# A change to a kernel

A Trainium2 kernel in raw Bass. Each change is traced through the code before it is run; then its result is given, and at the end why.

## The inputs

From the reference program:

~~~python
D_MODEL = 1024
BATCH = 1
SEQ = 512
DEPTH = 1
MOBA_HEADS = 8
MOBA_HEAD_DIM = 64
MOBA_BLOCK = 256
MOBA_TOPK = 3
MOBA_Q_CHUNK = 32
GLA_HEADS = 4
GLA_DK = D_MODEL // 2 // GLA_HEADS
GLA_DV = D_MODEL // GLA_HEADS
GLA_GATE_RANK = 16
GLA_GATE_TAU = 16.0
GLA_CHUNK = 64
T5_BUCKETS = 32
T5_MAX_DIST = 128
D_FF = 4 * D_MODEL
EPS = 1e-6
MOBA_WIDTH = MOBA_HEADS * MOBA_HEAD_DIM
GLA_K_WIDTH = GLA_HEADS * GLA_DK
GLA_V_WIDTH = GLA_HEADS * GLA_DV
IN_SPLIT_SIZES = (MOBA_WIDTH, MOBA_WIDTH, MOBA_WIDTH,
                  GLA_K_WIDTH, GLA_K_WIDTH, GLA_V_WIDTH, GLA_GATE_RANK, GLA_V_WIDTH,
                  D_MODEL, D_MODEL)
IN_SPLIT_POINTS = tuple(sum(IN_SPLIT_SIZES[:i + 1]) for i in range(len(IN_SPLIT_SIZES) - 1))
D_IN = sum(IN_SPLIT_SIZES)
DEPTH_2 = 2
FOX_HEADS = 8
FOX_HEAD_DIM = 64
FOX_WIDTH = FOX_HEADS * FOX_HEAD_DIM
RET_HEADS = 4
RET_HEAD_DIM = 128
RET_WIDTH = RET_HEADS * RET_HEAD_DIM
MIX_WIDTH = FOX_WIDTH + RET_WIDTH
D_FF_2 = 4 * D_MODEL
def setup_inputs(seed=0):
    out = dict(first_inputs(seed))
    for name, value in second_inputs(seed + 1).items():
        if name != "x":
            out[name + "_2"] = value
    return out
def setup_inputs(seed=0):
    import zlib
    import numpy as np
    out = dict(_drawn_inputs(seed))
    spreads = {}
    factors = {'moba_q_norm_g': 8.0,
     'moba_k_norm_g': 8.0,
     'gla_gate_bias': 3.581,
     'gla_out_norm_g': 3.25,
     'ret_gn_g_2': 8.0}
    for name, (base, spread) in spreads.items():
        noise = np.random.default_rng([zlib.crc32(name.encode()), seed]).standard_normal(out[name].shape)
        drawn = base * np.exp(spread * noise) if base else spread * noise
        out[name] = jnp.asarray(drawn.astype(out[name].dtype))
    for name, factor in factors.items():
        out[name] = (out[name] * factor).astype(out[name].dtype)
    return out
~~~

## The kernel

This version passes the check below. Parts that the changes do not touch are left out, as marked.

~~~python
from contextlib import ExitStack
import numpy as np
import concourse.bass as bass
from concourse import mybir
F32 = mybir.dt.float32
F32R = mybir.dt.float32r
BF16 = mybir.dt.bfloat16
U32 = mybir.dt.uint32
ALU = mybir.AluOpType
ACT = mybir.ActivationFunctionType
AX = mybir.AxisListType
KB = 1024
S = 512
# ... lines 14 to 38 left out
def flat(ws):
    out = []
    for w in ws:
# ... lines 42 to 45 left out
        else:
            out.append(w)
# ... lines 48 to 51 left out
class Queue:
    def __init__(self, sem):
        self.sem, self.ops, self.seen = sem, [], {}
    def op(self, fn, *waits, sem=None, inc=1, signal=True):
        need = {}
        for s, v in flat(waits):
            if v > self.seen.get(s, 0):
                need[s] = max(need.get(s, 0), v)
        self.seen.update(need)
        s = (sem or self.sem) if signal else None
        if s:
            s.n += inc
        self.ops.append((list(need.items()), fn, s, inc))
        return (s, s.n) if s else None
# ... lines 66 to 72 left out
def build(nc, xT, w_in, gate_up, w_bm, w_bg, w_out, w_up, w_down, w_in2, w_out2, w_ff1, w_ff2,
          consts, params, out, vrev, cneg):
    ctx = ExitStack()
    with ctx:
# ... lines 77 to 81 left out
        PE, V, A, G, SP = (Queue(sem(n)) for n in ("s_pe", "s_dve", "s_act", "s_pool", "s_sp"))
# ... lines 83 to 103 left out
        H = at("H", g0 + 12, [128, 8, S])
        ident, blk = cst[:, 0:128], cst[:, 128:256]
# ... lines 106 to 108 left out
        banks = [ctx.enter_context(nc.psum_tensor(f"ps{i}", [128, 512], F32)) for i in range(8)]
        free = [None] * 8
# ... lines 111 to 113 left out
        def slab(src, k0, k1, c0, c1, kind):
            v = src.rearrange("(k p) c -> p k c", p=128)[:, k0:k1, c0:c1]
# ... lines 116 to 120 left out
            slabs.append([(v, nk, ncol, 0)])
            for j, c in enumerate(cuts):
                pieces.append((n, 0, c, j == len(cuts) - 1))
        def pair_cols(src, j):
            v = src.rearrange("(k p) c -> p k c", p=128)
            n = len(slabs)
            slabs.append([(v[:, :, c:c + 128], 8, 128, o) for o, c in ((0, 128 * j), (1024, 512 + 128 * j))])
            pieces.append((n, 0, (0, 8, 0, 128), False))
            pieces.append((n, 1, (0, 8, 0, 128), True))
        def cols(src, c0, c1, k0=0, k1=8):
            for c in range(c0, c1, 256):
                slab(src, k0, k1, c, min(c + 256, c1), "T")
        def values(src, c0, c1):
            for c in range(c0, c1, 512):
                for k in (0, 4):
                    slab(src, k, k + 4, c, c + 512, "V")
# ... lines 137 to 183 left out
        def prepare(low=V):
# ... lines 185 to 190 left out
            src = stage[n % 2][:, o:o + nk * ncol].rearrange("p (k c) -> p k c", k=nk)[:, k0:k1, c0:c1]
            size = (k1 - k0) * (c1 - c0)
            m = c1 - c0
            if m <= 16:
                both = wh[i % 4][:, 0:8 * (32 + m)].rearrange("p (k c) -> p k c", k=8)
                hi, lo = both[:, :, 0:m], both[:, :, 32:32 + m]
            else:
                hi, lo = (w[i % 4][:, 0:size].rearrange("p (k c) -> p k c", k=k1 - k0) for w in (wh, wl))
            t_hi = A.op(lambda e: e.activation(hi, src, ACT.Copy), st_landed[n], w_free[i % 4], sem=s_whi)
            t_lo = low.op(lambda e: e.tensor_tensor(lo, src, hi.bitcast(F32), ALU.subtract),
                          st_landed[n], t_hi, w_free[i % 4], sem=s_wlo if low is V else None)
            if m <= 16:
                t_lo = [t_lo, V.op(lambda e: e.memset(both[:, :, m:32].bitcast(F32), 0.0), w_free[i % 4], sem=s_wlo)]
            w_tok[i] = (both if m <= 16 else hi, lo, t_hi, t_lo)
# ... lines 205 to 207 left out
        def piece(ahead=3):
            i = state["use"]
            state["use"] += 1
            while state["prep"] < min(i + ahead, len(pieces)):
                prepare()
            return i, w_tok[i]
        class Act:
            def __init__(self, hi, lo):
                self.hi, self.lo, self.t, self.free = hi, lo, [None] * 8, None
        P, Q = Act(Phi, Plo), Act(Qhi, Qlo)
        def product(o, w, k, c, x, kx, first, last, *waits, tok=slice(0, S), t_x=None):
            hi, lo, t_hi, t_lo = w
            PE.op(lambda e: e.matmul(o, hi[:, k, c], x.hi[:, kx, tok], start=first, stop=False),
                  t_hi, t_x or x.t[kx], list(waits), signal=False)
            PE.op(lambda e: e.matmul(o, hi[:, k, c], x.lo[:, kx, tok], start=False, stop=False), signal=False)
            return PE.op(lambda e: e.matmul(o, lo[:, k, c], x.hi[:, kx, tok], start=False, stop=last),
# ... lines 224 to 240 left out
        def gemm_thin(x, dst, wait):
# ... lines 242 to 244 left out
            for k in range(8):
                for v in (x.hi, x.lo):
                    last = k == 7 and v is x.lo
                    t = PE.op(lambda e, k=k, v=v, last=last: e.matmul(
                        banks[b][0:n, :], w[:, k, :], v[:, k, :], start=(k == 0 and v is x.hi), stop=last),
# ... lines 250 to 269 left out
        def gemm_tok(x, evac):
            for q in range(4):
                i, (hi, lo, t_hi, t_lo) = piece()
                for b in range(4):
                    for k in range(2):
# ... lines 275 to 277 left out
                        PE.op(lambda e, k=k, kk=kk, sl=sl, o=o, hi=hi: e.matmul(o, x.hi[:, kk, sl], hi[:, k, :],
                                                                                start=(kk == 0), stop=False),
                              t_hi, x.t[kk], free[b] if kk == 0 else None, signal=False)
                        PE.op(lambda e, k=k, kk=kk, sl=sl, o=o, hi=hi: e.matmul(o, x.lo[:, kk, sl], hi[:, k, :],
                                                                                start=False, stop=False), signal=False)
                        t = PE.op(lambda e, k=k, kk=kk, sl=sl, o=o, lo=lo: e.matmul(o, x.hi[:, kk, sl], lo[:, k, :],
# ... lines 284 to 292 left out
        def step_background():
            while background:
# ... lines 295 to 297 left out
                except StopIteration:
                    background.pop(0)
        pending = []
        def after_ticks(n, f):
            pending.append([n, f])
        def tick():
# ... lines 304 to 309 left out
            while pace[1] >= 1.0:
                pace[1] -= 1.0
                step_background()
        def later(*what):
            for f in what:
                for _ in range(3):
                    yield
                f()
        def spaced(what, n):
            for f in what:
                for _ in range(n):
                    yield
                f()
        def finish_background():
            while background:
                step_background()
        def split(x, k, src, t_src, sc=None, after=None):
            hi, lo = x.hi[:, k, :], x.lo[:, k, :]
            if sc is None:
                t1 = A.op(lambda e: e.activation(hi, src, ACT.Copy), t_src, x.free, after)
                t2 = V.op(lambda e: e.tensor_tensor(lo, src, hi.bitcast(F32), ALU.subtract), t1, t_src, x.free, after)
            else:
                t1 = A.op(lambda e: e.activation(hi, src, ACT.Copy, scale=sc), t_src, x.free, after)
                t2 = V.op(lambda e: e.scalar_tensor_tensor(out=lo, in0=src, scalar=sc, in1=hi.bitcast(F32),
                                                           op0=ALU.mult, op1=ALU.subtract), t1, t_src, x.free, after)
            x.t[k] = [t1, t2]
            return [t1, t2]
# ... lines 337 to 362 left out
        sq = [at("sq0", g0 + 80, [128, S]), at("sq1", g0 + 82, [128, S])]
        sq_free, rb_free = [None, None], [None]
        t_acc = None
        for k in range(8):
            split(P, k, H[:, k, :], [t_x[k // 2], t_prm], prm[:, V_G1 + k:V_G1 + k + 1])
            t_s = A.op(lambda e, k=k: e.activation(sq[k % 2][:, :], H[:, k, :], ACT.Square), t_x[k // 2], sq_free[k % 2])
            if k == 0:
                t_acc = V.op(lambda e: e.tensor_copy(accq[:, :], sq[0][:, :]), t_s, done(PE))
            else:
                t_acc = V.op(lambda e, k=k: e.tensor_tensor(accq[:, :], accq[:, :], sq[k % 2][:, :], ALU.add),
                             t_s, t_acc)
            sq_free[k % 2] = t_acc
# ... lines 375 to 378 left out
        t_const = [c9, t_prm, t_cst]
        def rms_scale(t_acc, rb_use=None):
            t_m = PE.op(lambda e: e.matmul(banks[4][:, :], onec[:, :], accq[:, :], start=True, stop=True),
                        t_acc, free[4], t_const)
            t = A.op(lambda e: e.activation(tB[:, :], banks[4][:, :], ACT.Ln, bias=epsc), t_m, rb_free[0], t_const)
# ... lines 384 to 388 left out
        def first_scale():
            rms_scale(t_acc)
            for i in range(4):
                t_m = PE.op(lambda e, i=i: e.matmul(banks[5][:, i:i + 1], accq[:, 128 * i:128 * i + 128],
                                                    onec[:, 0:1], start=True, stop=True), t_acc)
            t = A.op(lambda e: e.activation(rcol[:, 4:8], banks[5][:, 0:4], ACT.Ln, bias=epsc), t_m)
            free[5] = t
            t_rtok.append(A.op(lambda e: e.activation(rtok, rcol[:, 4:8], ACT.Exp, scale=-0.5), t))
        Eb = [at(f"E{i}", g0 + 10 + 2 * i, [128, S]) for i in range(2)]
        val = [at(f"val{i}", g0 + 14 + 2 * i, [128, S]) for i in range(2)]
        def pair_ring(name, off):
            return [[at(f"{name}{what}{i}", off + 2 * n + 6 * i, [128, S], F32R)
                     for n, what in enumerate(("qs", "kh", "kl"))] for i in range(2)]
        ring = [pair_ring(f"m{p}", g0 + 18 + 12 * p) for p in range(2)]
        vv = at("vv", g0 + 42, [128, 4, 8, 128], F32R)
        pS = [at(f"pS{i}", g0 + 58 + 2 * i, [128, S]) for i in range(4)]
        PT = [at(f"PT{i}", g0 + 66 + 6.5 * i, [128, 13, 128], F32R) for i in range(2)]
        ym = at("ym", g0 + 84, [128, 4, S])
        gqk = at("gqk", 80, [128, 8, S])
        gv = at("gv", 96, [128, 4, 1024])
        nm, sm, ri = stat[:, 0:32], stat[:, 32:64], stat[:, 64:96]
        def t5_bias():
            rev = at("rev", g0 + 69, [128, 640])
            lhs = at("t5col", g0 + 72, [33, 128])
            t5 = bass.AP(tensor=prm[:, :].tensor, offset=V_T5, ap=[[V_END, 33], [1, 8], [0, 16]])
            t_l = V.op(lambda e: e.tensor_copy(lhs[:, :].rearrange("p (h c) -> p h c", h=8), t5), t_prm)
            t = []
            for b, c in ((6, 0), (7, 320)):
                t_m = PE.op(lambda e, b=b, c=c: e.matmul(banks[b][:, 0:320], lhs[:, :], oh[:, c:c + 320], start=True,
                                                         stop=True), t_l, t_oh, free[b])
                t.append(V.op(lambda e, b=b, c=c: e.tensor_copy(rev[:, c:c + 320], banks[b][:, 0:320]), t_m))
                free[b] = t[-1]
            many = bass.AP(tensor=rev[:, :].tensor, offset=0, ap=[[640, 128], [0, 8], [1, 640]])
            return G.op(lambda e: e.dma_start(vrev.rearrange("h (a b) c -> (h a) b c", b=8), many), t, sem=s_c[8], inc=16)
        s_E = [sem(f"s_E{i}") for i in range(2)]
        t_E, E_free = {}, {}
        def load_E(h, *waits):
            src = bass.AP(tensor=vrev.tensor, offset=vrev.offset + 127 + h * 128 * 640, ap=[[639, 128], [1, S]])
            t_E[h] = G.op(lambda e: e.dma_start(Eb[h % 2][:, :], src), list(waits), sem=s_E[h % 2], inc=16)
        def to_sb(dst, t_r):
            def f(o, t, dst=dst):
                return V.op(lambda e: e.tensor_tensor(dst, o, rB[0:o.shape[0], :], ALU.mult), t, t_r)
            return f
        def hp(h):
            return slice(64 * (h % 2), 64 * (h % 2) + 64)
        s_dup = [[sem(f"s_dup{p}{i}") for i in range(2)] for p in range(2)]
        class Heads:
            def __init__(self, ring):
                self.ring, self.t, self.last_score = ring, {}, {}
            def ready(self, h):
                return h > 7 or len(self.t.get(h, ())) == 2
            def tiles(self, h):
                return self.ring[h // 2 % 2][h % 2]
            def room(self, j):
                if j < 2:
                    return None
                while j - 2 not in self.last_score:
                    step_background()
                return self.last_score[j - 2]
            def queries(self, j, src, t, sc, *waits):
                wait = [self.room(j), list(waits)]
                ts = []
                for h in (2 * j, 2 * j + 1):
                    qs, r, other = self.tiles(h)[0], hp(h), hp(h + 1)
                    hi, x = qs[r, :], src[r, :]
                    t1 = A.op(lambda e, hi=hi, x=x: e.activation(hi, x, ACT.Copy, scale=sc), t, wait)
                    t2 = V.op(lambda e, hi=hi, x=x, qs=qs, other=other: e.scalar_tensor_tensor(
                        out=qs[other, :], in0=x, scalar=sc, in1=hi.bitcast(F32), op0=ALU.mult, op1=ALU.subtract), t1, t)
                    self.t.setdefault(h, []).append([t1, t2])
                    ts += [t1, t2]
                return ts
            def keys(self, j, src, t, *waits):
                wait = [self.room(j), list(waits)]
                ts = []
                for h in (2 * j, 2 * j + 1):
                    _, kh, kl = self.tiles(h)
                    r, other, s = hp(h), hp(h + 1), s_dup[j % 2][h % 2]
                    hi, lo, x = kh[r, :], kl[r, :], src[r, :]
                    t1 = A.op(lambda e, hi=hi, x=x: e.activation(hi, x, ACT.Copy), t, wait)
                    t2 = V.op(lambda e, hi=hi, lo=lo, x=x: e.tensor_tensor(lo, x, hi.bitcast(F32), ALU.subtract), t1, t)
                    G.op(lambda e, hi=hi, kh=kh, other=other: e.dma_start(kh[other, :], hi), t1, wait, sem=s, inc=16)
                    t3 = G.op(lambda e, lo=lo, kl=kl, other=other: e.dma_start(kl[other, :], lo), t2, wait, sem=s, inc=16)
                    self.t.setdefault(h, []).append([t1, t2, t3])
# ... lines 472 to 481 stand in the diff
            rb_free[0] = t
            gain = prm[:, V_MK:V_MK + 1] if m % 2 else mqs
            t = V.op(lambda e: e.scalar_tensor_tensor(out=v[:, :], in0=v[:, :], scalar=gain, in1=s[:, :],
                                                      op0=ALU.mult, op1=ALU.mult), t)
            sq_free[m % 2] = t
            if m % 2:
                val_free[1] = heads.keys(j, v, t, t_xread)
            else:
                val_free[0] = heads.queries(j, v, t, 1.0, t_xread)
        def softmax_heads(heads, vv, t_v, bias_of, finished):
            t_max, t_exp, t_ri, t_pt, t_norm, biases = {}, {}, {}, {}, {}, {}
            hi_T, lo_T = PT
            def bias_for(n):
                if n < 32:
                    biases[n] = bias_of(n // 4, n % 4)
            def scores(n):
                if n >= 32:
                    return
                h, i = n // 4, n % 4
                w, sb, p, c = 128 * (i + 1), 4 + n % 2, pS[n % len(pS)], n
                bias, t_b = biases[n]
                qs, kh, kl = heads.tiles(h)
                q = qs[:, 128 * i:128 * i + 128]
                PE.op(lambda e: e.matmul(banks[sb][:, 0:w], q, kh[:, 0:w], start=True, stop=False),
                      heads.t[h], free[sb], signal=False)
                t = PE.op(lambda e: e.matmul(banks[sb][:, 0:w], q, kl[:, 0:w], start=False, stop=True))
                if n % 8 == 7:
                    heads.last_score[n // 8] = t
                t = V.op(lambda e: e.tensor_tensor_reduce(p[:, 0:w], banks[sb][:, 0:w], bias, -1.0, 3.0e38,
                                                          ALU.add, ALU.min, nm[:, c:c + 1]), t, t_b, pS_free[n % len(pS)])
                free[sb] = bias_read[n % 2] = bias_done[n] = t
                t_max[n] = t
            def exponentials(n):
                if n >= 32:
                    return
                w, p, c = 128 * (n % 4 + 1), pS[n % len(pS)], n
                t_exp[n] = A.op(lambda e: e.activation(p[:, 0:w], p[:, 0:w], ACT.Exp, bias=nm[:, c:c + 1], scale=-1.0,
                                                       accum_out=sm[:, c:c + 1]), t_max[n])
            def reciprocals(n):
                if 0 <= n < 32:
                    t_ri[n] = V.op(lambda e: e.reciprocal(ri[:, n:n + 1], sm[:, n:n + 1]), t_exp[n])
            def normalise(n):
                if 0 <= n < 32:
                    w, p = 128 * (n % 4 + 1), pS[n % len(pS)]
                    t_norm[n] = A.op(lambda e: e.activation(p[:, 0:w], p[:, 0:w], ACT.Copy, scale=ri[:, n:n + 1]), t_ri[n])
            def turn(n):
                h, i = n // 4, n % 4
                w, p = 128 * (i + 1), pS[n % len(pS)]
                t = t_norm[n]
                for j in range(i + 1):
                    t2 = PE.op(lambda e, j=j: e.transpose(banks[6][:, 128 * j:128 * j + 128],
                                                          p[:, 128 * j:128 * j + 128], ident), t, free[6])
                pS_free[n % len(pS)] = t2
# ... lines 535 to 543 stand in the diff
                    for x in (hi_T, lo_T):
                        last = j == 3 and x is lo_T
# ... lines 546 to 553 stand in the diff
                while not heads.ready((n + 3) // 4):
# ... lines 555 to 560 stand in the diff
                if n >= 4 and n % 4 == 0:
                    weigh(n // 4 - 1)
                exponentials(n + 3)
# ... lines 564 to 571 stand in the diff
            t1 = A.op(lambda e: e.activation(hi, o8, ACT.Copy, scale=sc), t, list(waits))
            t2 = V.op(lambda e: e.scalar_tensor_tensor(out=lo, in0=o8, scalar=sc, in1=hi.bitcast(F32),
                                                       op0=ALU.mult, op1=ALU.subtract), t1, t)
            return [t1, t2]
        def both_halves(dst, o, t, *waits):
            t1 = A.op(lambda e: e.activation(dst, o[64:128, :], ACT.Copy), t, list(waits))
            return V.op(lambda e: e.tensor_tensor(dst, o[0:64, :], dst, ALU.add), t1, t)
        pS_free, PT_free = [None] * 4, [None]
        t_mv = [None] * 4
        bias_done = {}
        bias_read = [None, None]
        moba = Heads(ring)
        def ev_val(m):
# ... lines 585 to 591 stand in the diff
        t_vrev = t5_bias()
        PT_free[0] = [t_vrev, c8, t_maskf]
        load_E(0, t_vrev, t_xread, t_rB, t_rtok)
        load_E(1)
        def ev_mv(b, o, t):
            t_mv[b] = split_values(vv, b, o, t, rtok[:, b:b + 1], t_rtok)
            return t_mv[b]
        gemm_tok(P, ev_mv)
        ym_t = [None] * 4
        def moba_done(h, o, t):
            ym_t[h // 2] = both_halves(ym[hp(h), h // 2, :], o, t)
            return ym_t[h // 2]
        def moba_bias(h, i):
            if i == 1 and 1 <= h < 7:
                load_E(h + 1, bias_done[4 * h - 1])
            return Eb[h % 2][:, 128 * (3 - i):S], t_E[h]
        background.append(softmax_heads(moba, vv, t_mv, moba_bias, moba_done))
        glow = at("glow", g0 + 94, [16, 512])
        t_glow = []
        pace[0] = 0.42
        t_gqk = [None] * 8
        def ev_gqk(j):
            def ev(o, t):
                t_gqk[j] = to_sb(gqk[:, j, :], t_rB)(o, t)
                return t_gqk[j]
            return ev
        for ev in (ev_val(2), ev_val(3), ev_gqk(0), ev_gqk(1), ev_val(4), ev_val(5), ev_gqk(2), ev_gqk(3),
                   ev_gqk(4), ev_val(6), ev_val(7), ev_gqk(5), ev_gqk(6), ev_gqk(7)):
            gemm(P, 8, ev)
        t_gv = []
        for half in range(2):
            def ev_gv(b, o, t, half=half):
                t_gv.append(V.op(lambda e: e.tensor_scalar(gv[:, b, 512 * half:512 * half + 512], o, rtok[:, b:b + 1],
                                                           None, ALU.mult), t, t_rtok))
                return t_gv[-1]
            gemm_tok(P, ev_gv)
        finish_background()
        t = gemm_thin(P, glow[:, :], None)
        t_glow.append(V.op(lambda e: e.tensor_tensor(glow[:, :], glow[:, :], rB[0:16, :], ALU.mult), t, t_rB))
        t_moba = [ym_t, PT_free, pS_free, free[4:8]]
        go = at("go", g0 + 28, [128, 8, S])
        gm = at("gm", g0 + 44, [128, 8, S])
        on = at("on", g0 + 60, [128, 8, S])
        Sst = at("Sst", g0 + 12, [128, 8, 256])
        b16 = at("b16", g0 + 20, [128, S])
        tm1 = at("tm1", g0 + 22, [128, S])
        tm2 = at("tm2", g0 + 24, [128, S])
        rst = at("rst", g0 + 26, [128, S])
        kiv = at("kiv", g0 + 76, [128, S])
        kdT = at("kdT", g0 + 78, [128, 4, 128])
        AT = at("AT", g0 + 10, [128, 4, 128])
        tg0 = V.op(lambda e: e.memset(rst[:, :], 1.0), t_moba)
        tg0 = V.op(lambda e: e.memset(rst[:, 0:S:64], 0.0), tg0)
        tg1 = V.op(lambda e: e.memset(AT[:, :, :], 0.0), t_moba, t_rB, t_rtok)
        t_on = [None] * 4
        def log_sigmoid(z, bias, n, t, w_a, w_b, dst_a, dst_b):
            t1 = A.op(lambda e: e.activation(dst_a, z, ACT.Abs, bias=bias), t, w_a)
            t1 = A.op(lambda e: e.activation(dst_a, dst_a, ACT.Exp, scale=-1.0), t1)
            t1 = A.op(lambda e: e.activation(dst_a, dst_a, ACT.Ln, bias=1.0), t1)
            t2 = V.op(lambda e: e.tensor_scalar(dst_b, z, bias, 0.0, ALU.add, ALU.min), t, t1, w_b)
            t3 = V.op(lambda e: e.tensor_tensor(dst_a, dst_b, dst_a, ALU.subtract), t2)
            return t3, t2
        def gla():
            last = [tg0, tg1]
            for hd in range(4):
                qd, kt = gqk[:, hd, :], gqk[:, 4 + hd, :]
                t = PE.op(lambda e, hd=hd: e.matmul(banks[4][:, :], gup[:, 128 * hd:128 * hd + 128], glow[:, :],
                                                    start=True, stop=True), t_gup, t_glow, free[4])
                bias = prm[:, V_GB + hd:V_GB + hd + 1]
                t, t_z = log_sigmoid(banks[4][:, :], bias, 128, t, [last, t_moba], [last, t_moba],
                                     tm1[:, :], tm2[:, :])
                free[4] = t_z
                t_b = V.op(lambda e: e.tensor_tensor_scan(b16[:, :], rst[:, :], tm1[:, :], 0.0, ALU.mult, ALU.add),
                           t, tg0, last)
                t_e = A.op(lambda e: e.activation(tm2[:, :], b16[:, :], ACT.Exp, scale=1.0 / 16), t_b)
                t_n = A.op(lambda e: e.activation(kiv[:, :], b16[:, :], ACT.Exp, scale=-1.0 / 16), t_b, last)
                t_q = V.op(lambda e, qd=qd: e.scalar_tensor_tensor(out=qd, in0=qd, scalar=float(128 ** -0.5),
                                                                   in1=tm2[:, :], op0=ALU.mult, op1=ALU.mult),
                           t_e, t_gqk[hd])
                t_ki = V.op(lambda e, kt=kt: e.tensor_tensor(kiv[:, :], kiv[:, :], kt, ALU.mult), t_n, t_gqk[4 + hd])
                b3 = b16[:, :].rearrange("p (n c) -> p n c", c=64)
                bl = bass.AP(tensor=b16[:, :].tensor, offset=63, ap=[[S, 128], [64, 8], [0, 64]])
                t_d = V.op(lambda e: e.tensor_tensor(tm1[:, :].rearrange("p (n c) -> p n c", c=64), b3, bl,
                                                     ALU.subtract), t_b)
                t_d = A.op(lambda e: e.activation(tm1[:, :], tm1[:, :], ACT.Exp, scale=-1.0 / 16), t_d)
                t_d = V.op(lambda e, kt=kt: e.tensor_tensor(tm1[:, :], tm1[:, :], kt, ALU.mult), t_d)
                yield
                for _ in range(7):
                    yield
# ... lines 681 to 685 left out
                t_at = V.op(lambda e: e.copy_predicated(AT[:, :, :], gmb, banks[4][:, :].rearrange(
                    "p (i c) -> p i c", i=4)), t, last, t_const)
# ... lines 688 to 694 left out
                yield
                yield
                t_s, t_sq = None, []
                for n in range(7):
# ... lines 699 to 710 left out
                    if n % 2:
                        yield
                yield
                for vh in range(2):
                    b = 6 + vh
                    if vh:
                        yield
# ... lines 718 to 731 left out
                    tt = A.op(lambda e, o=o, vh=vh: e.activation(sq[vh][:, :], o, ACT.Square), t_o, sq_free[vh])
                    t_sq.append(tt)
                yield
                yield
                t = V.op(lambda e: e.tensor_tensor(sq[0][:, :], sq[0][:, :], sq[1][:, :], ALU.add), t_sq)
                sq_free[1] = t
                yield
                sq_free[0] = tp = PE.op(lambda e: e.matmul(banks[5][:, :], onev[:, :], sq[0][:, :], start=True,
                                                           stop=True), t, free[5], t_const)
# ... lines 741 to 744 left out
                for vh in range(2):
                    o = on[:, 2 * hd + vh, :]
                    t2 = V.op(lambda e, o=o, vh=vh: e.scalar_tensor_tensor(
                        out=o, in0=o, scalar=prm[:, V_GO + vh:V_GO + vh + 1], in1=tm1[:, :],
                        op0=ALU.mult, op1=ALU.mult), t)
                t_on[hd] = t2
                last = [last, t2, t_s, t_at]
                yield
        background.append(gla())
# ... lines 754 to 768 left out
        def gate_output(j):
            s = sq[j % 2]
            t = A.op(lambda e: e.activation(s[:, :], go[:, j, :], ACT.Sigmoid), t_go[j], sq_free[j % 2])
            t = V.op(lambda e: e.tensor_tensor(s[:, :], go[:, j, :], s[:, :], ALU.mult), t)
            t = V.op(lambda e: e.tensor_tensor(go[:, j, :], on[:, j, :], s[:, :], ALU.mult), t, t_on)
            sq_free[j % 2] = t
# ... lines 775 to 780 left out
        background.append(spaced([lambda j=j: gate_output(j) for j in range(8)], 3))
        background.append(spaced([lambda j=j: sigmoid_of(gm, j, t_gm) for j in range(8)], 3))
# ... lines 783 to 789 left out
        background.append(spaced([lambda j=j: sigmoid_of(gh, j, t_gg) for j in range(8)], 1))
        background.append(spaced([lambda j=j: split(P, j, go[:, j, :], t_go[j]) for j in range(8)], 2))
# ... lines 792 to 803 left out
        for j in range(8):
            def ev(o, t, j=j):
                t1 = V.op(lambda e: e.tensor_tensor(gh[:, j, :], o, gh[:, j, :], ALU.mult), t, t_gg[j])
                t2 = V.op(lambda e: e.tensor_tensor(gh[:, j, :], gh[:, j, :], gm[:, j, :], ALU.add), t1, t_gm[j])
                t_gg[j] = t2
# ... lines 809 to 813 left out
        for j in range(8):
# ... lines 815 to 819 left out
            s = sq[j % 2]
            t_s = A.op(lambda e, j=j, s=s: e.activation(s[:, :], H[:, j, :], ACT.Square), t_h[j], sq_free[j % 2])
            if j == 0:
                t_acc = V.op(lambda e: e.tensor_copy(accq[:, :], sq[0][:, :]), t_s, done(PE))
            else:
                t_acc = V.op(lambda e, s=s: e.tensor_tensor(accq[:, :], accq[:, :], s[:, :], ALU.add), t_s, t_acc)
            sq_free[j % 2] = t_acc
        rl = [at("rl0", g0 + 28, [128, S]), at("rl1", g0 + 30, [128, S])]
        fq2 = [at("f0", g0 + 32, [128, S]), at("f1", g0 + 34, [128, S])]
        def hidden(scale_tok=None):
            t_start = done(PE, V, A)
            rl_free, f_free = [t_start, t_start], [t_start, t_start]
            def up(j, o, t):
# ... lines 833 to 839 left out
                t = A.op(lambda e: e.activation(f[:, :], r[:, :], ACT.Square), t_r, f_free[j % 2])
# ... lines 841 to 844 left out
        def ff(up, first):
            for g in range(4):
                for j in range(2 if g == 0 else 0, 8):
                    gemm(P, 8, lambda o, t, j=j: up(j, o, t))
                for j in range(6 if g == 3 else 8):
# ... lines 850 to 858 left out
                    if g == 3:
                        yield j
# ... lines 861 to 877 left out
        class Norm:
# ... lines 879 to 882 left out
            def tile(self, j):
# ... lines 884 to 888 left out
                if j == 1:
                    background.append(spaced([self.centre], 3))
# ... lines 891 to 899 left out
            def deviate(self, k, sl):
                t = V.op(lambda e: e.tensor_tensor(d8[:, k, sl], H[:, k, sl], cB[:, sl], ALU.subtract),
                         t_h[k], self.t_c, self.start)
                self.d[k] = [self.d[k], t]
                if k == 0:
                    self.acc2 = A.op(lambda e: e.activation(acc2[:, sl], d8[:, k, sl], ACT.Square), t, self.start)
                    self.d[k] = self.acc2
                    return
                s = sq[k % 2]
                t = A.op(lambda e: e.activation(s[:, sl], d8[:, k, sl], ACT.Square), t, sq_free[k % 2])
                self.d[k] = t
                self.pending.append((k, sl, s, t))
                if len(self.pending) > 1:
                    self.add()
            def add(self):
                k, sl, s, t = self.pending.pop(0)
                self.acc2 = V.op(lambda e: e.tensor_tensor(acc2[:, sl], acc2[:, sl], s[:, sl], ALU.add), t, self.acc2)
                sq_free[k % 2] = self.acc2
# ... lines 918 to 921 left out
            def mean(self, sl):
# ... lines 923 to 926 left out
                t = V.op(lambda e: e.tensor_tensor(qB[:, sl], muB[:, sl], cB[:, sl], ALU.subtract), t_m, self.start)
                self.q = A.op(lambda e: e.activation(qB[:, sl], qB[:, sl], ACT.Square), t)
                for k in range(8):
                    q = V if k < 2 else G
                    self.d[k] = q.op(lambda e, k=k: e.tensor_tensor(d8[:, k, sl], H[:, k, sl], muB[:, sl],
                                                                    ALU.subtract), t_m, t_h[k], self.d[k])
            def scale(self, sl):
                t = PE.op(lambda e: e.matmul(banks[5][:, sl], onec[:, :], acc2[:, sl], start=True, stop=True),
                          self.acc2, free[5])
                t = V.op(lambda e: e.tensor_tensor(qB[:, sl], banks[5][:, sl], qB[:, sl], ALU.subtract), t, self.q)
# ... lines 937 to 943 left out
            def shifted(self, k, sl, vb, keep):
                th = A.op(lambda e: e.activation(H[:, k, sl], d8[:, k, sl], ACT.Identity,
                                                 bias=prm[:, vb + k:vb + k + 1]), self.d[k])
                if keep:
                    t2 = A.op(lambda e: e.activation(P.hi[:, k, sl], H[:, k, sl], ACT.Copy), th, P.free)
                    t3 = V.op(lambda e: e.tensor_tensor(P.lo[:, k, sl], H[:, k, sl], P.hi[:, k, sl].bitcast(F32),
                                                        ALU.subtract), t2)
                    return th, [t2, t3]
                return th, th
        def last_pair(norm, scale, vg, vb, nxt, out_half=None):
            two = [(piece(3 - p), (next_bank(), 6 + p)) for p in range(2)]
            def part(p, hf, ks):
# ... lines 956 to 962 left out
                if scale:
                    t1 = V.op(lambda e: e.scalar_tensor_tensor(out=H[:, j, sl], in0=H[:, j, sl], scalar=scale,
                                                               in1=banks[b][:, sl], op0=ALU.mult, op1=ALU.add),
                              t, t_h[j])
                else:
                    t1 = V.op(lambda e: e.tensor_tensor(H[:, j, sl], H[:, j, sl], banks[b][:, sl], ALU.add),
# ... lines 969 to 1033 left out
            sq_free[:] = [norm.acc2, norm.acc2]
# ... lines 1035 to 1062 left out
        for L in range(2):
# ... lines 1064 to 1081 left out
            def ev_fl(o, t, L=L):
                t3, t2 = log_sigmoid(o, prm[0:8, V_BF + L:V_BF + L + 1], 8, t, t_ph, t_ph, lsg, lsb)
                box.append(t3)
                return t2
# ... lines 1086 to 1095 left out
            def query_sums():
# ... lines 1097 to 1099 left out
                t_cq.append(V.op(lambda e: e.tensor_copy(stat[:, 96:128], banks[6][:, 0:32]), t1))
                free[6] = t_cq[0]
            pS_free[:], PT_free[:] = [t_park, t_park, t_ph, t_ph], [[t_cn, t_c, t_ph]]
# ... lines 1103 to 1105 left out
            def load_cb(h, L=L):
                src = cneg[L][h:h + 1, :]
                t_Cb[h] = G.op(lambda e: e.dma_start(Cb[h % 2][:, :], bass.AP(
                    tensor=src.tensor, offset=src.offset, ap=[[0, 128], [1, S]])),
# ... lines 1110 to 1129 left out
            def first_heads():
# ... lines 1131 to 1133 left out
                background.append(softmax_heads(fox, fvv, t_fv, fox_bias, fox_done))
            pace[0] = 0.3
            after_ticks(12, first_heads)
# ... lines 1137 to 1142 left out
            def ev_r(j):
                def ev(o, t):
                    sc = 1.0 if j < 4 else float(128 ** -0.5)
                    t1 = V.op(lambda e: e.scalar_tensor_tensor(out=rdst(j), in0=o, scalar=sc, in1=tab[:, 0, :],
                                                               op0=ALU.mult, op1=ALU.mult), t, t_tab, t_ph, Q.free)
                    t2 = V.op(lambda e: e.scalar_tensor_tensor(out=rb[0:64, :], in0=o[64:128, :], scalar=sc,
                                                               in1=tab[64:128, 1, :], op0=ALU.mult, op1=ALU.mult),
                              r_free[0])
                    t3 = V.op(lambda e: e.scalar_tensor_tensor(out=rb[64:128, :], in0=o[0:64, :], scalar=sc,
                                                               in1=tab[0:64, 1, :], op0=ALU.mult, op1=ALU.mult))
                    t_r[j] = V.op(lambda e: e.tensor_tensor(rdst(j), rdst(j), rb[:, :], ALU.add), t1, t2, t3)
                    r_free[0] = t_r[j]
                    return t3
# ... lines 1156 to 1169 left out
            t_fox = [Q.t[3], PT_free, pS_free, free[4:8], bias_read, yf_free]
# ... lines 1171 to 1175 left out
            def normed(h, t_o):
                t = A.op(lambda e: e.activation(wk[:, :], yr[:, h, :], ACT.Square), t_o, t_fox, t_y[h - 1] if h else None)
# ... lines 1178 to 1180 left out
                yield
# ... lines 1182 to 1185 left out
            def retention():
                it_free, norm = t_fox, iter(())
                for h in range(4):
                    t_it = []
                    for j in range(4):
# ... lines 1191 to 1198 left out
                        t_it.append(t)
                        if j % 2:
                            next(norm, None)
                            yield
                    next(norm, None)
                    yield
# ... lines 1205 to 1213 left out
                    yield
                for _ in norm:
                    yield
                    yield
            background.append(retention())
            pace[0] = 0.62
            t_rg, gated = [None] * 4, []
            def gate():
                for j in range(4):
                    if j not in gated and t_y[j] and t_rg[j]:
                        gated.append(j)
# ... lines 1225 to 1249 left out
            sq_free[:] = [done(PE, V), done(PE, V)]
# ... lines 1251 to 1261 left out
            for j in ff(up, alpha):
                if norm is None:
                    sq_free[:] = [done(PE, V), done(PE, V)]
# ... lines 1265 to 1294 left out
def kernel(**inputs):
# ... lines 1296 to 1327 left out
    vrev = nc.dram_tensor("vrev", (8, 128, 640), _mybir.dt.float32, kind="Internal").ap()
    cneg = nc.dram_tensor("cneg", (2, 8, 512), _mybir.dt.float32, kind="Internal").ap()
# ... lines 1330 to 1334 left out
~~~

## The check

Each version is built for the chip and then run in the instruction-level simulator with its race detector on. The run must end, and the outputs must be finite and agree with the reference within bounds. A version can fail by a data race, a semaphore race, a deadlock, NaN or inf, wrong values, a read of memory that it has not written, or a refusal by the build. The simulator fills memory that was never written with NaN and refuses most reads of bytes that still belong to an earlier tile.

## Change 1, to the kernel above

~~~diff
--- before.py
+++ after.py
@@ -472,10 +472,22 @@
                     ts += [t1, t2]
                 return ts
         val_free = [None, None]
-        def qk_norm(heads, m, t_in):
+        owed = []
+        def settle():
+            while owed:
+                owed.pop(0)()
+        def qk_square(heads, m, t_in):
+            v, s = val[m % 2], sq[m % 2]
+            t = A.op(lambda e: e.activation(s[:, :], v[:, :], ACT.Square), t_in, sq_free[m % 2])
+            after_ticks(7, lambda: qk_mean(heads, m, t))
+        def qk_mean(heads, m, t):
+            settle()
+            s = sq[m % 2]
+            t = PE.op(lambda e: e.matmul(banks[7][:, :], blk, s[:, :], start=True, stop=True), t, free[7], t_const)
+            sq_free[m % 2] = free[7] = t
+            after_ticks(2, lambda: qk_scale(heads, m, t))
+        def qk_scale(heads, m, t):
             j, v, s = m // 2, val[m % 2], sq[m % 2]
-            t = A.op(lambda e: e.activation(s[:, :], v[:, :], ACT.Square), t_in, sq_free[m % 2])
-            t = PE.op(lambda e: e.matmul(banks[7][:, :], blk, s[:, :], start=True, stop=True), t, free[7], t_const)
             t = A.op(lambda e: e.activation(tB[:, :], banks[7][:, :], ACT.Ln, bias=epsc), t, rb_free[0])
             free[7] = t
             t = A.op(lambda e: e.activation(s[:, :], tB[:, :], ACT.Exp, scale=-0.5), t)
@@ -535,9 +547,11 @@
                 hi, lo = (x[:, i:4 * i + 1:3, :] for x in (hi_T, lo_T))
                 src = banks[6][:, 0:w].rearrange("p (j q) -> p j q", j=i + 1)
                 t = A.op(lambda e: e.activation(hi, src, ACT.Copy), t2, PT_free[0])
-                t2 = V.op(lambda e: e.tensor_tensor(lo, src, hi.bitcast(F32), ALU.subtract), t, t2)
-                free[6] = [t, t2]
-                t_pt.setdefault(h, []).append([t, t2])
+                def low():
+                    t3 = V.op(lambda e: e.tensor_tensor(lo, src, hi.bitcast(F32), ALU.subtract), t, t2)
+                    free[6] = [t, t3]
+                    t_pt.setdefault(h, []).append([t, t3])
+                owed.append(low)
             def weigh(h):
                 o = banks[7][:, :]
                 for j in range(4):
@@ -546,8 +560,10 @@
                         t = PE.op(lambda e, j=j, x=x, last=last: e.matmul(
                             o[:, 128 * j:S], vv[:, j, h, :], x[:, 4 * j:3 * j + 4, :].rearrange("p b c -> p (b c)"),
                             start=(j == 0 and x is hi_T), stop=last), t_pt[h], t_v, free[7], signal=last)
-                PT_free[0] = t
-                free[7] = finished(h, o, t)
+                PT_free[0] = free[7] = t
+                def end():
+                    free[7] = finished(h, o, t)
+                owed.append(end)
             bias_for(0)
             bias_for(1)
             for n in range(-3, 32):
@@ -555,6 +571,7 @@
                     yield
                 reciprocals(n + 2)
                 normalise(n + 1)
+                settle()
                 scores(n + 3)
                 bias_for(n + 5)
                 yield
@@ -564,8 +581,11 @@
                 if n >= 0:
                     turn(n)
                 yield
+            settle()
             yield
             weigh(7)
+            yield
+            settle()
         def split_values(vv, b, o, t, sc, *waits):
             o8 = o.rearrange("p (h d) -> p h d", h=8)
             hi, lo = vv[:, b, :, 0:64], vv[:, b, :, 64:128]
@@ -585,7 +605,7 @@
             def ev(o, t):
                 t1 = V.op(lambda e: e.tensor_tensor(val[m % 2][:, :], o, rB[:, :], ALU.mult),
                           t, t_rB, t_xread, val_free[m % 2])
-                after_ticks(9, lambda: qk_norm(moba, m, t1))
+                after_ticks(2, lambda: qk_square(moba, m, t1))
                 return t1
             return ev
         gemm_pair(P, ev_val(0), ev_val(1), between=first_scale)
~~~

### Trace

1. The diff, hunk by hunk.
 - Hunk 1: `qk_norm` becomes `qk_square` (ACT, `sq`), `qk_mean` 7 ticks later (PE, bank 7) and `qk_scale` 2 ticks after that (ACT reads bank 7, writes `tB` and `sq`). It adds `owed` and `settle`.
 - Hunk 2: in `turn`, the Vector subtraction from bank 6 moves into `low`, queued on `owed`. `free[6]` and `t_pt` are set there.
 - Hunk 3: `weigh` sets `PT_free[0] = free[7] = t`. The reader `finished` moves into `end`, also on `owed`.
 - Hunks 4 and 5: `settle()` before `scores(n + 3)`, then after the loop before `weigh(7)`, and again after `weigh(7)`.
 - Hunk 6: `after_ticks(9, qk_norm)` becomes `after_ticks(2, qk_square)`.

2. Names and closures. `Queue.op` stores the lambda and fixes the waits at the call. In `low`, the names `hi`, `lo`, `src`, `t`, `t2`, `h` belong to one call of `turn`, and its result is the new name `t3`. Each call of `turn` has its own frame. In `end`, `o`, `t` and `h` belong to one call of `weigh`, and `t` is not rebound after its loop. In `qk_mean`, the stored lambda uses `s` and not `t`. Each name resolves to the intended value.

3. Bank 6. Can `turn(n+1)` overwrite it before `low` of `turn(n)` is issued? One loop trip is two background steps: A (reciprocals, normalise, settle, scores) and B (weigh, exponentials, turn). `turn(0)` in B queues `low`. A of n=1 calls `settle()`, giving `free[6] = [t, t3]`. `turn(1)` in the next B then waits for both readers. Middle trip n=16 repeats this. After `turn(31)` comes `yield`, then `settle()`. Bank 6 stays ordered.

4. `t_pt` and `PT`. `weigh(0)` runs in B of n=4; A of n=4 has settled `low` of `turn(3)`, so `t_pt[0]` has four entries. `weigh(7)` follows the settle after the loop. `turn(4)` comes after `weigh(0)` in the same step, and its ACT write waits on `PT_free[0]`, the last weigh matmul. The later Vector write of `lo` waits on `t`, that ACT operation, so it is behind the same matmul.

5. Bank 7 between `weigh` and `end`. The token in `free[7]` then covers only the PE write, so a second writer of bank 7 would pass the reader. The next `weigh` is four trips later, after several settles. `qk_mean` calls `settle()` before it takes `free[7]`, so `end` has installed the reader token. The final `settle()` after `weigh(7)` comes before the generator ends, so `free[4:8]` taken into `t_moba` includes the last reader. This direction holds.

6. The opposite direction: bank 7 between `qk_mean` and `qk_scale`. The write is `e.matmul(banks[7][:, :], blk, s[:, :], ...)`, followed by `sq_free[m % 2] = free[7] = t`. The read is `e.activation(tB[:, :], banks[7][:, :], ACT.Ln, ...)`, issued two ticks later, and only there does `free[7]` become the ACT token. In those two ticks `free[7]` names the write alone. `settle()` does not help, because `qk_scale` sits in `pending`, not in `owed`. Is there a second writer in that gap?

7. First candidate: m=0 and m=1. Both come from `gemm_pair(P, ev_val(0), ev_val(1), between=first_scale)`. Its body is left out. `first_scale` produces `rB`, which both evacuations multiply by. `pair_cols` makes the two pieces halves of one slab, which points to two products built together and evacuated one after the other. If no two ticks separate the evacuations, the sequence is:
 - tick T+2: `qk_square(0)` into `sq[0]`, `qk_square(1)` into `sq[1]`;
 - tick T+9: `qk_mean(0)` writes bank 7, `free[7]` = PE token a; `qk_mean(1)` waits on `free[7]` = a only and writes bank 7, token b;
 - tick T+11: `qk_scale(0)` issues `Ln` on bank 7 waiting on a; `qk_scale(1)` issues `Ln` waiting on b.
 
 Nothing makes matmul b wait for the first `Ln`, and the first `Ln` does not wait for b. Before the change `qk_norm(0)` set `free[7]` to its ACT token before `qk_norm(1)` issued a matmul. A spacing of one tick gives the same overlap; only two or more close it.

8. What the chip does there: TensorE writing a bank while ScalarE reads it is a `PSUM_COLLISION`, by the Trainium skill's PSUM page, and the reader gets wrong data. If the write is later than the first mean but earlier than the read, head pair 0's queries take the keys' norm. The race detector sees an unordered write and read in either case.

9. Second candidate: `weigh` inside a gap. Assume one tick per k in `gemm` (the body is left out). Counting ticks from `pace[0] = 0.42`, evacuations fall at 8 (m=2), 16 (m=3), 40 (m=4), 48 (m=5), 80 and 88. The means fall at 17, 25, 49, 57, 89, 97, and the scales two later. B of n is step 2(n+3)+2, so `weigh(0)` is step 16 (tick 36 to 39) and `weigh(1)` is step 24 (tick 55 to 58, by the starting remainder in `pace[1]`). For m=5 the gap covers ticks 57 and 58, so `weigh(1)` falls inside for part of the remainders. `weigh(2)` (tick 74 to 77) and `weigh(3)` (93 to 96) miss. This hit is possible but depends on hidden lines.

10. `sq` and `val`. `sq[m % 2]` has no protecting token from square to mean. The next square of that parity is four gemms later, about 32 ticks for m=2 to m=4, and between m=0 and m=2 stands `gemm_tok`. `val_free` is set at 11 ticks, well before the next evacuation of that parity. `room(2)` at about tick 51 finds `last_score[0]`, set by `scores(7)` in step 15, so no deadlock appears.

11. Operand rules: every moved instruction keeps its engine and operands; the Vector and Scalar engines read the PSUM banks and no GpSimd operation touches PSUM. No space changes.

12. Weighing. The deferrals through `owed` are closed by `settle()`. The split of mean and scale is not: the bank is held with only its writer's token. The pair m=0, m=1 is the first meeting, and it is near certain if `gemm_pair` evacuates both products together, which its use suggests; the `weigh(1)` meeting is a second chance. The forecast is a data race on PSUM bank 7 between the second mean matmul and the first `Ln`. The remaining doubt is the hidden body of `gemm_pair` and `tick`.

Verdict before the run: it fails with a data race (chance of passing: 24 in 100).

### Result

The version failed with a data race.

~~~text
PsumBankConflict: PSUM bank conflict (core 0): PE WRITE(ps7) and the earlier Activation READ(ps7) both use PSUM bank 7, partitions 0-31, and nothing orders them: the earlier instruction is Activation instruction #34 and engine PE is only synchronized with Activation instructions through #32.
Prior Instruction I-1332 : ACT Activation wait:S[s_pe]>=8 out=[dt.float32@tB_73_set:[[512, 128], [1, 512]]] in=[dt.float32@ps7_set:[[512, 128], [1, 512]], dt.float32@rcol_71_set+8:[[16, 128], [1, 1]], 1, 0] func=ActivationFunctionType.Ln  update:S[s_act]++1
Current Instruction I-7968 :  PE Matmult wait:S[s_pe]>=8 out=[dt.float32@ps7_set:[[512, 128], [1, 512]]] in=[dt.float32@sq1_80_set:[[512, 128], [1, 512]], dt.float32@cst_63_set+128:[[256, 128], [1, 128]]] start_tensor_calc=True stop_tensor_calc=True tile_size=(128, 128) tile_position=(0, 0)  update:S[s_pe]++1
~~~

## Trying a fix

Step 7 found it: the current PE matmul reads `sq1` into `ps7`, so it is `qk_mean(1)`; Activation #34 is the first `Ln`, and PE knows Activation only through #32. The repair queues the bank's reader on `owed`, settling before `weigh` (step 9) and `t5_bias` too.

~~~diff
--- before.py
+++ after.py
@@ -486,11 +486,14 @@
             t = PE.op(lambda e: e.matmul(banks[7][:, :], blk, s[:, :], start=True, stop=True), t, free[7], t_const)
             sq_free[m % 2] = free[7] = t
-            after_ticks(2, lambda: qk_scale(heads, m, t))
-        def qk_scale(heads, m, t):
+            def drain():
+                free[7] = A.op(lambda e: e.activation(tB[:, :], banks[7][:, :], ACT.Ln, bias=epsc), t, rb_free[0])
+                rb_free[0] = A.op(lambda e: e.activation(s[:, :], tB[:, :], ACT.Exp, scale=-0.5), free[7])
+                sq_free[m % 2] = rb_free[0]
+            owed.append(drain)
+            after_ticks(2, lambda: qk_scale(heads, m))
+        def qk_scale(heads, m):
+            settle()
             j, v, s = m // 2, val[m % 2], sq[m % 2]
-            t = A.op(lambda e: e.activation(tB[:, :], banks[7][:, :], ACT.Ln, bias=epsc), t, rb_free[0])
-            free[7] = t
-            t = A.op(lambda e: e.activation(s[:, :], tB[:, :], ACT.Exp, scale=-0.5), t)
-            rb_free[0] = t
+            t = sq_free[m % 2]
             gain = prm[:, V_MK:V_MK + 1] if m % 2 else mqs
             t = V.op(lambda e: e.scalar_tensor_tensor(out=v[:, :], in0=v[:, :], scalar=gain, in1=s[:, :],
@@ -554,4 +557,5 @@
                 owed.append(low)
             def weigh(h):
+                settle()
                 o = banks[7][:, :]
                 for j in range(4):
@@ -610,4 +614,5 @@
             return ev
         gemm_pair(P, ev_val(0), ev_val(1), between=first_scale)
+        settle()
         t_vrev = t5_bias()
         PT_free[0] = [t_vrev, c8, t_maskf]
~~~

`qk_mean(1)` settles the first `drain` before it takes `free[7]`, so its matmul waits for that `Ln`. `Exp` is issued with `Ln`, so `tB` is handed on through `rb_free[0]`. `drain` calls no `room`, so settling inside the generator cannot re-enter it. No space is added. The main risk is a second fault that this stop hid, such as a reuse of `sq` or `val` whose spacing rests on left-out lines. Chance of passing: 80 in 100.

The patched version passed the check.

The run confirms that the ordering closes the reported conflict, a cure (not run on a chip). The name `sq1` alone fits any odd m; the waits bear out `qk_mean(1)`. The matmul and the `Ln` both wait for `S[s_pe]>=8`, while the token of the mean of m=2 is at least 10 (five signals in `first_scale`, two in `t5_bias`, three means). `Ln` and `Exp` may now be issued before the two ticks are over, which gives up part of the deferral. No run tested the `settle()` calls in `weigh` and before `t5_bias` alone. `sq_free` still lacks the square's token until `qk_mean`.

## Why change 1 failed

The PSUM page of the Trainium skill asks that two engines on one bank and quadrant be ordered. The old `qk_norm` issued matmul and `Ln` in one call, so the next writer always took the ACT token. A chip would be harmed too (not run): overlapping accesses raise `PSUM_COLLISION` and give the reader wrong data, and a matmul wholly before `Ln` would give the queries the keys' norm.

The trace in hindsight. The forecast of a data race on bank 7 was right; steps 6 and 7 decide it. Step 7 rested on the hidden `gemm_pair` and `tick`, and the run bears out the order it drew.

Step 7's "only two or more close it" is loose: at exactly two, `qk_scale(0)` and `qk_mean(1)` share a tick, and the hidden `tick` decides. Step 10's "four gemms later" holds for m=2 to 4 and 3 to 5; from 4 to 6 and 5 to 7 it is five, about 40 ticks at the rate assumed in step 9, still harmless.

Step 9's second meeting, `weigh(1)` in the gap of m=5, rests on that assumed rate and no run showed it. The patched version closes it all the same, with the `settle()` at the head of `weigh`.

To carry over. When a PSUM bank's write and its read are split into separately deferred steps, check what the bank's free token names in between, and whether every writer of the bank that can be issued in between is made to wait for the pending read, here by issuing that read first.
